# A change to a kernel

A Trainium2 kernel in raw Bass. Each change is traced through the code before it is run; then its result is given, and at the end why.

## The inputs

From the reference program:

~~~python
D_MODEL = 1024
BATCH = 1
SEQ = 512
DEPTH = 1
EPS = 1e-6
D_MIX = D_MODEL
GLA_HEADS = 4
GLA_DK = 64
GLA_DV = 128
GLA_WIDTH = GLA_HEADS * GLA_DV
GLA_QK_WIDTH = GLA_HEADS * GLA_DK
GLA_GATE_RANK = 16
GLA_GATE_NORMALIZER = 16.0
GLA_CHUNK = 64
SSD_HEADS = 8
SSD_HEAD_DIM = 64
SSD_WIDTH = SSD_HEADS * SSD_HEAD_DIM
SSD_GROUPS = 2
SSD_STATE = 64
SSD_CONV = 4
SSD_CHUNK = 128
SSD_BC_WIDTH = SSD_GROUPS * SSD_STATE
SSD_CONV_DIM = SSD_WIDTH + 2 * SSD_BC_WIDTH
IN_SIZES = (GLA_QK_WIDTH, GLA_QK_WIDTH, GLA_WIDTH, GLA_GATE_RANK, GLA_WIDTH,
            SSD_WIDTH, SSD_CONV_DIM, SSD_HEADS)
IN_TOTAL = (2 * GLA_QK_WIDTH + 2 * GLA_WIDTH + GLA_GATE_RANK
            + SSD_WIDTH + SSD_CONV_DIM + SSD_HEADS)
PEER_HEADS = 8
PEER_KEYS = 128
PEER_EXPERTS = PEER_KEYS * PEER_KEYS
PEER_TOPK = 16
PEER_DQ = 256
PEER_HALF = PEER_DQ // 2
PEER_BLOCK = 128
DEPTH_2 = 2
CHUNK = 64
N_A_LAYERS = DEPTH_2 // 2
N_B_LAYERS = DEPTH_2 - N_A_LAYERS
GMLP_BLOCK = 128
LN_EPS = 1e-5
def setup_inputs(seed=0):
    out = dict(first_inputs(seed))
    for name, value in second_inputs(seed + 1).items():
        if name != "x":
            out[name + "_2"] = value
    return out
def setup_inputs(seed=0):
    import zlib
    import numpy as np
    out = dict(_drawn_inputs(seed))
    spreads = {}
    factors = {'gla_norm_w': 3.313,
     'a_ln_b_2': 6.16,
     'ssd_conv_b': 3.333,
     'ssd_norm_w': 4.134,
     'norm_ffn_w': 3.382}
    for name, (base, spread) in spreads.items():
        noise = np.random.default_rng([zlib.crc32(name.encode()), seed]).standard_normal(out[name].shape)
        drawn = base * np.exp(spread * noise) if base else spread * noise
        out[name] = jnp.asarray(drawn.astype(out[name].dtype))
    for name, factor in factors.items():
        out[name] = (out[name] * factor).astype(out[name].dtype)
    return out
~~~

## The kernel

This version passes the check below. Parts that the changes do not touch are left out, as marked.

~~~python
import numpy as np
import concourse.bass as bass
from concourse import mybir
from contextlib import ExitStack
F32 = mybir.dt.float32
F32R = mybir.dt.float32r
I32 = mybir.dt.int32
U32 = mybir.dt.uint32
BF16 = mybir.dt.bfloat16
F16 = mybir.dt.float16
ALU = mybir.AluOpType
ACT = mybir.ActivationFunctionType
# ... lines 13 to 27 left out
for _name, _k in (("mix", 8), ("ffn", 8), ("fin", 8), ("g2", 64), ("kv", 8), ("glab", 2), ("glan", 1),
# ... lines 29 to 32 left out
IN_A, IN_V, IN_Z, IN_G, W_OUT, W_Q, W_U, W_V = 0, 11, 15, 19, 23, 31, 47, 175
A_V, A_U, A_O, F0, W_K, W_V2, W_Q2, W_O2, F1, NT = 303, 311, 319, 327, 391, 399, 407, 415, 423, 487
LIN = (0, 1, 2, 3, 4)
XS = {"in": "DDDDDDDD", "out": "DDDDDDDD", "q": 16 * "D", "av": "DDDDDDDD", "ao": "PDPDPDPD", "up0": 16 * "D",
      "k": 16 * "D", "q2": "DDDDDDDD", "o2": "PPPPPPDD", "up1": 16 * "D"}
SUMS = (("in", 8), ("s0", 2), ("s1", 2), ("q", 8), ("fin", 8), ("av", 8),
        ("mo", 8), ("up0", 8), ("f0", 8), ("k", 8), ("o2", 8), ("up1", 8), ("f1", 8))
KEPT = ("in", "av", "up0", "k", "up1")
# ... lines 41 to 44 left out
        self.i, self.n, self.sq, self.add, self.sb, self.rs, self.kept, self.spr = i, n, sq, add, sb, rs, kept, spr
        self.hf = hf
def sum_counts():
    out, i, sq, add, sb, rs, kept, spr, hf = {}, 0, 0, 0, 0, 0, 0, 0, 0
# ... lines 49 to 51 left out
        i, sq, add, sb, hf = i + 1 + two, sq + n + 2 * two, add + max(0, n - 2 - two), sb + n - 1, hf + 2 * two
# ... lines 53 to 55 left out
def build_program(nc, A, out):
# ... lines 57 to 65 left out
    hT = sb("hT", [128, 8, T])
# ... lines 67 to 84 left out
    fing = sb("fing", [128, 8])
# ... lines 86 to 182 left out
    at = ExitStack()
    kTs = sb("kTs", [128, 8, T], scope=at)
    qTs = sb("qTs", [128, 8, T], scope=at)
    vs = sb("vs", [128, 4, 1024], scope=at)
    sc_ = sb("sc_", [128, 4, 1280], scope=at)
    pt = sb("pt", [128, 2, 1280], scope=at)
    mx = sb("mx", [128, 4, 3, 4], scope=at)
    at.close()
# ... lines 191 to 206 left out
    s_xt, s_xh, s_xlp, s_xld = sem("s_xt"), sem("s_xh"), sem("s_xlp"), sem("s_xld")
# ... lines 208 to 224 left out
    U_POOL = [W_U + n for n in range(4, SEC0 + 4)]
    U_POOL += [W_U + SEC0 + 10 * tc + h + 4 for tc in range(4) for h in range(8)]
    U_TURNS = [n for n in range(W_U + 4, W_U + 128) if (n in U_POOL) != (n - 1 in U_POOL) and n > W_U + 4]
# ... lines 228 to 233 left out
    def split_hi(act, n):
        if n >= NT:
            return
        act.wait_ge(s_wd[n % 4], 16 * (n // 4 + 1))
        if n >= 4:
            act.wait_ge(s_wuse, n - 3)
        act.activation(wh[:, n % 4, :], wraw[:, n % 4, :], ACT.Copy).then_inc(s_wh, 1)
    def split_lo(pool, n):
        if n >= NT:
            return
        if n in (4, W_Q + 2, W_Q + 4, A_V + 1, A_V + 2, A_V + 4, F0 + 2, F0 + 4, W_K, W_K + 4, F1 + 2, F1 + 4) or n in U_TURNS:
            pool.wait_ge(s_wl, n)
        pool.wait_ge(s_wh, n + 1)
        pool.tensor_tensor(wl[:, n % 4, :], wraw[:, n % 4, :], wh[:, n % 4, :].bitcast(F32),
                           ALU.subtract).then_inc(s_wl, 1)
    freed = {}
    def bank_free(pe, b):
        if b in freed:
            pe.wait_ge(*freed[b])
    def three(pe, o, ah, al, bh, bl, start, stop):
        pe.matmul(o, ah, bh, start=start, stop=False)
        pe.matmul(o, ah, bl, start=False, stop=False)
        return pe.matmul(o, al, bh, start=False, stop=stop)
    turn = {"n": 2}
    def lin_banks(k):
        b = [LIN[(turn["n"] + i) % 5] for i in range(k)]
        turn["n"] += k
        return b
    B_INA = [0, 1, 2, 3, 4, 0, 1, 2, 3, 0, 1]
    B_TOK4 = [0, 1, 2, 3]
    B_OUT = [4, 5, 6, 0, 1, 2, 3, 4, 0, 1]
    B_Q = lin_banks(16)
    B_U = lin_banks(128)
    B_AU, B_AO = lin_banks(8), lin_banks(10)
# ... lines 268 to 278 stand in the diff
        per = kcs // 8
        i = 0
        while i < len(ms):
            group = list(first) if i == 0 and first else [ms[i]]
            for g in group:
                bank_free(pe, banks[g])
            halves = i == 0 and per == 1 and x is not None and len(x) == 16
            if halves:
                first_halves(pe, tile0, group, banks, x, beside, late)
            for q in range(0 if halves else per):
                for g in group:
                    pe.wait_ge(s_wl, tile0 + per * g + q + 1)
                for k in range(8):
                    kc = 8 * q + k
                    if i == 0 and x is not None:
                        pe.wait_ge(*x[kc])
                    for g in group:
                        s = (tile0 + per * g + q) % 4
                        cs = slice(k * 128, k * 128 + 128)
                        mm = three(pe, ps[banks[g]][:, t0:T], wh[:, s, cs], wl[:, s, cs], xh[:, kc, t0:T],
                                   xl[:, kc, t0:T], kc == 0, kc == kcs - 1)
                        if k == 7:
                            mm.then_inc(s_wuse, 1)
                    if each is not None:
                        each(group[-1], kc)
            if halves and late is not None:
                group.append(late)
            for g in group:
                freed[banks[g]] = done(g)
            i += len(group)
    def first_halves(pe, tile0, group, banks, x, beside, late):
        def chunk(g, hf, kc):
# ... lines 311 to 313 left out
            mm = three(pe, ps[banks[g]][:, ts], wh[:, w, cs], wl[:, w, cs], Xh[:, kc, ts], Xl[:, kc, ts], kc == 0, kc == 7)
            if hf and kc == 7:
                mm.then_inc(s_wuse, 1)
        for hf in range(2):
            for kc in range(8):
# ... lines 319 to 321 left out
                if hf == 0 and beside and kc in beside:
                    beside[kc](pe)
                if hf and late is not None:
                    if kc == 0:
                        bank_free(pe, banks[late])
                    chunk(late, 0, kc)
        if late is not None:
            for kc in range(8):
                chunk(late, 1, kc)
    def last_halves(pe, name, tile0, banks, done, read, root=5, spread=(6, 7), xh=None, xl=None, kcs=8):
        xh, xl = xh or Xh, xl or Xl
        per = kcs // 8
        for hf in range(2):
            ts = HALF[hf]
            for m in (6, 7):
                b = banks[2 * hf + m]
                bank_free(pe, b)
                for kc in range(kcs):
                    n, cs = tile0 + per * m + kc // 8, slice(kc % 8 * 128, kc % 8 * 128 + 128)
                    if hf == 0 and kc % 8 == 0:
                        pe.wait_ge(s_wl, n + 1)
                    mm = three(pe, ps[b][:, ts], wh[:, n % 4, cs], wl[:, n % 4, cs], xh[:, kc, ts], xl[:, kc, ts], kc == 0,
                               kc == kcs - 1)
                    if hf and kc % 8 == 7:
                        mm.then_inc(s_wuse, 1)
                    if hf and m == 6 and kc == per + 1:
                        root_pe(pe, name, root, 0)
                    if hf and m == 6 and kc == per + 5:
                        spread_pe(pe, name, spread[0], read(0), 0)
                if hf == 0:
# ... lines 352 to 359 stand in the diff
            pe.wait_ge(s_wl, n + 1)
            for k in range(2):
                kc = 2 * q + k
                if half == 0:
                    pe.wait_ge(*x[kc])
# ... lines 365 to 370 stand in the diff
                        mm.then_inc(s_wuse, 1)
                    if (kc, tc) in beside:
                        beside[kc, tc](pe)
            if q == 3:
                for tc in range(4):
                    freed[banks[tc]] = done(tc)
            if each is not None:
                each(q)
    def sum_square(act, name, c, src, hf=None):
        a, ts = N[name], slice(0, T) if hf is None else HALF[hf]
        if c == 0:
            act.wait_ge(s_sum, a.i)
            act.activation(sqacc[:, :], src, ACT.Square).then_inc(s_sq, 1)
        else:
            if c >= 3:
                act.wait_ge(s_add, a.add + c - 2)
            act.activation(sqb[:, (a.sb + c - 1) % 2, ts], src, ACT.Square).then_inc(s_sq, 1)
    def sum_add(dve, name, c):
        a = N[name]
        k = a.add + c - 1
        dve.wait_ge(s_sq, a.sq + c + 1)
        dve.wait_ge(s_add, k)
        dve.tensor_tensor(sqacc[:, :], sqacc[:, :], sqb[:, (a.sb + c - 1) % 2, :], ALU.add).then_inc(s_add, 1)
    def blocks_of(hf):
        return range(4) if hf is None else range(2 * hf, 2 * hf + 2)
    def root_pe(pe, name, b, hf=None, at=None):
        a, k = N[name], hf or 0
        if not at:
            bank_free(pe, b)
        parts = [sqacc, sqb[:, (a.sb + a.n - 2) % 2, :]]
        if hf is None:
            pe.wait_ge(s_add, a.add + a.n - 2)
            pe.wait_ge(s_sq, a.sq + a.n)
        else:
            parts.append(sqb[:, (a.sb + a.n - 3) % 2, :])
            pe.wait_ge(s_add, a.add + a.n - 3)
            pe.wait_ge(s_sq, a.sq + a.n + 2 * hf)
        for c in blocks_of(hf) if at is None else (at,):
            cs = slice(c * 128, c * 128 + 128)
            for p, part in enumerate(parts):
                mm = pe.matmul(ps[b][:, c:c + 1], part[:, cs], ones[:, 0:1], start=p == 0, stop=p == len(parts) - 1)
        if at in (None, 3):
            mm.then_inc(s_sum, 1)
            freed[b] = (s_root, a.i + k + 1)
    def root_beside(pe, name, b):
        return lambda m, kc: root_pe(pe, name, b, at=kc - 1) if 1 <= kc <= 4 else None
    def root_wide_pe(pe, name, b):
        a = N[name]
        bank_free(pe, b)
# ... lines 420 to 433 left out
    def root_act(act, name, b, scale, hf=None):
        a, cs = N[name], slice(blocks_of(hf)[0], blocks_of(hf)[-1] + 1)
        act.wait_ge(s_sum, a.i + (hf or 0) + 1)
        act.activation(rst4[:, a.rs, cs], ps[b][:, cs], ACT.Sqrt, bias=epsc[:, 0:1], scale=scale).then_inc(s_root, 1)
# ... lines 438 to 441 left out
    def spread_pe(pe, name, b, read, hf=None):
        a = N[name]
        pe.wait_ge(s_rec, a.i + (hf or 0) + 1)
        bank_free(pe, b)
# ... lines 446 to 470 left out
    def weight(w, i):
        return fing[:, i:i + 1] if w == "fing" else col(w, i)
    def fold_hi(act, name, c, w, i0, hf=None):
        ts = slice(0, T) if hf is None else HALF[hf]
        act.activation(Xh[:, c, ts], hT[:, c, ts], ACT.Identity, scale=weight(w, i0 + c)).then_inc(s_xh, 1)
    def fold_lo(dve, name, c, w, i0, hf=None):
        ts, e = slice(0, T) if hf is None else HALF[hf], c + 8 * (hf or 0)
        dve.wait_ge(s_xh, XH[name][e])
        dve.scalar_tensor_tensor(out=Xl[:, c, ts], in0=hT[:, c, ts], scalar=weight(w, i0 + c), in1=Xh[:, c, ts].bitcast(F32),
                                 op0=ALU.mult, op1=ALU.subtract).then_inc(XL[name][e][0], 1)
# ... lines 481 to 581 left out
    def turn_dt_pe(pe):
# ... lines 583 to 585 left out
        bank_free(pe, b)
# ... lines 587 to 592 left out
    def last_sums_pe(pe):
        b = AUX["acl"]
        pe.wait_ge(s_sd, 2)
        bank_free(pe, b)
# ... lines 597 to 599 left out
    def turn_b_pe(pe):
        b = AUX["bt"]
        pe.wait_ge(s_silu, 1)
        bank_free(pe, b)
# ... lines 604 to 607 left out
    def turn_x_pe(pe, tc):
        b = AUX[f"xd{tc}"]
        pe.wait_ge(s_silu, 6)
        bank_free(pe, b)
# ... lines 612 to 615 left out
    def ssd_scores_pe(pe):
        b = (AUX["sc0"], AUX["sc1"])
        for g in range(2):
            bank_free(pe, b[g])
# ... lines 620 to 627 left out
    def ssd_states_pe(pe):
        pe.wait_ge(s_sx, 4)
        for c in range(3):
            b = AUX[f"st{c}"]
            pe.wait_ge(s_xd, 2 * c + 2)
            bank_free(pe, b)
# ... lines 634 to 638 left out
    def ssd_pair_pe(pe, m):
# ... lines 640 to 645 left out
        bank_free(pe, b)
# ... lines 647 to 657 left out
    def gla_turn_pe(pe):
        pe.wait_ge(s_gd, 6)
        for k in range(2):
            b = AUX[f"kt{k}"]
            bank_free(pe, b)
# ... lines 663 to 668 left out
    def gla_scores_pe(pe):
        for m in range(2):
            b = (AUX[f"am{2 * m}"], AUX[f"am{2 * m + 1}"])
            for i in range(2):
                bank_free(pe, b[i])
# ... lines 674 to 681 left out
    def gla_states_pe(pe, tc):
# ... lines 683 to 685 left out
        for i in range(len(b)):
            bank_free(pe, b[i])
# ... lines 688 to 697 left out
    def gla_use_pe(pe, tc):
# ... lines 699 to 703 left out
        for q in range(2):
            bank_free(pe, b[q])
# ... lines 706 to 719 left out
    def gla_back_pe(pe, tc):
        b = FT[tc]
        pe.wait_ge(s_go, tc + 1)
        bank_free(pe, b)
# ... lines 724 to 727 left out
    def in_pe(pe):
# ... lines 729 to 755 left out
        root_pe(pe, "in", 5)
# ... lines 757 to 761 left out
        for m in range(2):
            b = 7 if m == 0 else 5
            bank_free(pe, b)
# ... lines 765 to 822 left out
    def in_act(act):
# ... lines 824 to 826 left out
        for c in range(8):
            if c % 2 == 0:
                act.wait_ge(s_x[c // 2], 16)
            fold_hi(act, "in", c, "mix", 0)
# ... lines 831 to 840 left out
        root_act(act, "in", 5, 1.0 / 1024)
# ... lines 842 to 1044 left out
    def in_dve(dve):
        dve.wait_ge(s_vec, 16)
        for c in range(8):
            dve.wait_ge(s_x[c // 2], 16)
            fold_lo(dve, "in", c, "mix", 0)
# ... lines 1050 to 1055 left out
        for c in range(1, 7):
            sum_add(dve, "in", c)
# ... lines 1058 to 1196 left out
    def out_pe(pe):
        def part(g, n, kc):
            if n == 0:
                pe.wait_ge(s_wl, W_OUT + g + 1)
                bank_free(pe, B_OUT[g])
# ... lines 1202 to 1207 left out
        for n in range(4):
            pe.wait_ge(*XL["out"][chunks[n]])
            for g in range(3):
                part(g, n, chunks[n])
# ... lines 1212 to 1216 left out
        for n in range(4):
            part(3, n, chunks[n])
        pe.wait_ge(*XL["out"][3])
        for n in range(4, 8):
            for g in range(3):
                part(g, n, chunks[n])
        for n in range(4, 8):
            part(3, n, chunks[n])
# ... lines 1225 to 1228 left out
    def second_root(name, read, root=1, spread=5):
        return {root: lambda pe: root_pe(pe, name, 5, 1), spread: lambda pe: spread_pe(pe, name, 7, read(1), 1)}
    def out_act(act):
# ... lines 1232 to 1241 left out
        root_act(act, "q", 5, 1.0 / 1024, 0)
# ... lines 1243 to 1247 left out
    def out_dve(dve):
        for m in range(6):
            dve.wait_ge(s_wuse, W_OUT + m + 1)
            dve.tensor_tensor(hT[:, m, :], hT[:, m, :], ps[B_OUT[m]][:, :], ALU.add).then_inc(s_ho, 1)
            if m >= 2:
                sum_add(dve, "q", m - 1)
        out_half_dve(dve, 0, 6)
        sum_add(dve, "q", 5)
# ... lines 1256 to 1307 left out
    def query_x_act(act):
        act.wait_ge(s_half, N["q"].hf + 2)
        for hf in range(2):
# ... lines 1311 to 1313 left out
            for c in range(8):
# ... lines 1315 to 1321 left out
                if n == 7:
                    root_act(act, "q", 5, 1.0 / 1024, 1)
    def score_bank(m):
        return 5 + m % 3
    def score_pe(pe, m):
# ... lines 1327 to 1330 left out
        bank_free(pe, b)
# ... lines 1332 to 1336 left out
    def query_pe(pe):
        pe_linear(pe, W_Q, [0, 1, 2], B_Q, XL["q"], lambda g: (s_qe, g + 1), first=(0, 1, 2),
                  beside=second_root("q", q_read, 3, 6))
# ... lines 1340 to 1409 left out
    def second_dve(dve, tc, part):
        k2, n0 = tc % 2, SEC_N * tc
        if part == 0:
# ... lines 1413 to 1419 left out
        if part < 8:
            h, n = part, n0 + 1 + 6 * part
            cf, c2 = cand[:, h % 2, :], cand2[:, h % 2, :]
            c3 = cf.rearrange("p (a b) -> p a b", b=16)
            dve.wait_ge(s_wh, W_U + SEC0 + 10 * tc + h + 5)
# ... lines 1425 to 1439 left out
        if part == 7:
# ... lines 1441 to 1465 left out
        if part == 8:
            equal(0)
            times(0)
        elif part == 9:
            equal(1)
            times(1)
        elif part == 10:
            total(0)
            total(1)
        elif part == 11:
# ... lines 1476 to 1495 left out
    def gate_pe(pe, i):
        k, j = i // 8, i % 8
        b = gate_bank(i // 4)
        if i % 4 == 0:
            bank_free(pe, b)
# ... lines 1501 to 1507 left out
    def up_pe(pe):
# ... lines 1509 to 1514 left out
        for m in range(128):
            pe_linear(pe, W_U, [m], B_U, None, lambda g: (s_gl, g + 1), t0=SP, each=each)
            if m in TURN:
                tc = TURN[m]
                b = gate_bank(tc)
                pe.wait_ge(s_sec, SEC_N * (tc + 1))
                bank_free(pe, b)
                for w in range(3):
                    mm = pe.transpose(ps[b][:, w * 128:(w + 1) * 128], slot[:, tc % 2, w, :], ident[:, :])
                mm.then_inc(s_itp, 1)
                freed[b] = (s_it, 3 * tc)
            if m == ROWTURN:
                x3 = fetch[0].rearrange("p (c t) -> p c t", t=128)
                pe.wait_ge(s_rsum, 128 // SP)
                for half in range(2):
                    b = 6 + half
                    bank_free(pe, b)
                    for c in range(4):
                        mm = pe.transpose(ps[b][:, c * 128:(c + 1) * 128], x3[:, 4 * half + c, :], ident[:, :])
                    mm.then_inc(s_rtp, 1)
                    freed[b] = (s_rx, half + 1)
    def gate_half(i):
        return (i // BW + NB) % 2, i % BW
    def gate_copy(act, q):
        half, at = gate_half(4 * q)
        block = 4 * q // BW
        act.wait_ge(s_gm, 4 * q + 4)
        if q == 0:
            act.wait_ge(s_it, 9)
        if block >= 2:
            act.wait_ge(s_gst, 16 * 16 * (block - 1))
        act.activation(gb[:, half, :, at:at + 4], ps[gate_bank(q)][:, :].rearrange("p (t i) -> p i t", t=4),
# ... lines 1547 to 1557 stand in the diff
            if m in EXPS:
                tc = EXPS[m]
                g = slot[:, tc % 2, 2, :]
                act.wait_ge(s_sec, SEC_N * tc + 50)
                act.activation(g, g, ACT.Exp).then_inc(s_secx, 1)
            if m in TURN:
                tc = TURN[m]
                act.wait_ge(s_itp, tc)
                ts = slice(tc * 128 - SP, tc * 128 + 128 - SP)
                if tc > 1:
                    act.wait_ge(s_iob, tc + 1)
                act.activation(gr[:, :], ps[gate_bank(tc)][:, 256:384], ACT.Copy).then_inc(s_it, 1)
                act.activation(gT[:, 0, ts], ps[gate_bank(tc)][:, 256:384], ACT.Copy).then_inc(s_it, 1)
                act.activation(iT[:, :, ts], ps[gate_bank(tc)][:, 0:256].rearrange("p (w t) -> p w t", w=2),
                               ACT.Copy).then_inc(s_it, 1)
            if m == ROWTURN:
                for half in range(2):
                    act.wait_ge(s_rtp, half + 1)
                    act.activation(xrow[:, half * 512:(half + 1) * 512], ps[6 + half][:, :],
                                   ACT.Copy).then_inc(s_rx, 1)
            if m >= 126:
                hh_act(act, m - 126)
    def up_dve(dve):
        for m in range(128):
            if W_U + m + 4 not in U_POOL:
                split_lo(dve, W_U + m + 4)
            if m >= 126:
                h_lo(dve, m - 126)
            if m == ROWSUM:
                x3 = fetch[0].rearrange("p (c t) -> p c t", t=128)
# ... lines 1588 to 1592 left out
            for tc, part in SEC.get(m, ()):
                second_dve(dve, tc, part)
# ... lines 1595 to 1635 left out
    def up_pool(pool):
        for n in range(4, SEC0 + 4):
            split_lo(pool, W_U + n)
        for tc in range(4):
# ... lines 1640 to 1644 left out
            for h in range(8):
                pool.wait_ge(s_sec, SEC_N * tc + 2 + 6 * h)
                split_lo(pool, W_U + SEC0 + 10 * tc + h + 4)
# ... lines 1648 to 1667 left out
    def up_sp(sp):
        for m in range(128):
            load_w(sp, W_U + m + 8)
# ... lines 1671 to 1716 left out
    s_vm, s_hp, s_tok = sem("s_vm"), sem("s_hp"), sem("s_tok")
# ... lines 1718 to 1721 left out
    def down_bank(half, tc):
        return 3 * half + tc
    B_BACK = (6, 7, 0, 1, 2, 3, 4, 5)
    VM = {("a", 0, 0): 1, ("a", 0, 1): 2, ("a", 0, 2): 3, ("a", 1, 0): 4, ("a", 1, 1): 5}
    VM.update({("d", dc): 6 + dc for dc in range(8)})
    def down_copy(half, tc):
        return vgt[:, 1:4, :].rearrange("p a t -> p (a t)")[:, (3 * half + tc) * 512:(3 * half + tc + 1) * 512]
    def down_three(pe, half, tc, m, start, stop):
        w, ts, cs = (W_V + m) % 4, slice(tc * 128, tc * 128 + 128), slice(half * 512, half * 512 + 512)
        return three(pe, ps[down_bank(half, tc)][:, :], Hh[:, m % 3, ts], Hl[:, m % 3, ts], wh[:, w, cs], wl[:, w, cs], start,
                     stop)
    def down_last_pe(pe, half, tc):
        for m in (126, 127):
            mm = down_three(pe, half, tc, m, False, m == 127)
            if (half, tc) == (1, 2):
                mm.then_inc(s_wuse, 1)
        if (half, tc) != (1, 2):
            mm.then_inc(s_vm, 1)
        freed[down_bank(half, tc)] = (s_tok, 3 * half + tc + 1)
    def down_back_pe(pe, half, tc):
        pe.wait_ge(s_tok, 3 * half + tc + 1)
        for c in range(4):
            b = B_BACK[4 * half + c]
            if tc == 0:
                bank_free(pe, b)
            pe.transpose(ps[b][:, SP + tc * 128:SP + tc * 128 + 128], down_copy(half, tc)[:, c * 128:(c + 1) * 128], ident[:, :])
    def down_fold_pe(pe, half):
        if half == 0:
            pe.wait_ge(s_va, SP)
            pe.wait_ge(s_hid, 1 + 128 // SP)
        for dc in range(4 * half, 4 * half + 4):
            b = B_BACK[dc]
# ... lines 1754 to 1767 stand in the diff
        pe.wait_ge(s_hl, 128)
        for tc in range(3):
            down_last_pe(pe, 0, tc)
        down_back_pe(pe, 0, 0)
        down_last_pe(pe, 1, 0)
        down_back_pe(pe, 0, 1)
        down_last_pe(pe, 1, 1)
        down_back_pe(pe, 0, 2)
        down_fold_pe(pe, 0)
        down_last_pe(pe, 1, 2)
        for tc in range(3):
            down_back_pe(pe, 1, tc)
        down_fold_pe(pe, 1)
    FOLD = foldI if SP < 128 else ident[:, :]
    def down_act(act):
        act.wait_ge(s_dot, SP)
        act.activation(hid[:, :], hid[:, :], ACT.Gelu).then_inc(s_hid, 1)
        for m in range(128):
            if m + 2 < 128:
                hh_act(act, m + 2)
            if m < 126:
                split_hi(act, W_V + m + 4)
        warm_sqrt(act)
        act.wait_ge(s_fing, 1)
        act.wait_ge(s_va, SP)
        def copy(half, tc):
            if (half, tc) == (1, 2):
                act.wait_ge(s_wuse, W_V + 128)
            else:
                act.wait_ge(s_vm, VM["a", half, tc])
            act.activation(down_copy(half, tc), ps[down_bank(half, tc)][:, :], ACT.Copy).then_inc(s_tok, 1)
        for half, tc in ((0, 0), (0, 1), (0, 2), (1, 0), (1, 1)):
# ... lines 1800 to 1812 stand in the diff
        root_act(act, "fin", 5, 1.0 / 1024)
        split_hi(act, A_V + 3)
    def down_dve(dve):
        for m in range(128):
            if m + 3 < 128:
                h_mul(dve, m + 3)
            if m + 2 < 128:
                h_lo(dve, m + 2)
            if m + 4 < 129:
                split_lo(dve, W_V + m + 4)
            if m == 2:
                dve.wait_ge(s_hid, 1)
                dve.wait_ge(s_gsp, 16 * (128 // SP))
                dve.tensor_tensor(hid[:, :], hid[:, :], gsp[:, :], ALU.mult).then_inc(s_hid, 1)
                if SP < 128:
                    dve.wait_ge(s_wuse, W_V)
                    dve.tensor_tensor(foldI, ident[:, 0:SP], ident[:, SP:2 * SP], ALU.add).then_inc(s_hid, 1)
                dve.tensor_tensor(fing[:, :], vec[:, COLS["fin"]:COLS["fin"] + 8], vec[:, COLS["g2"]:COLS["g2"] + 8],
                                  ALU.mult).then_inc(s_fing, 1)
            for k in VADD.get(m, ()):
                dve.wait_ge(s_vg[k % 4], 16 * (k // 4 + 1))
                if k == 0:
                    dve.wait_ge(s_hid, 2)
                    dve.tensor_scalar(va, vg[0], hid[:, 0:1], None, ALU.mult).then_inc(s_va, 1)
                else:
                    dve.wait_ge(s_va, k)
                    dve.scalar_tensor_tensor(out=va, in0=vg[k % 4], scalar=hid[:, k:k + 1], in1=va, op0=ALU.mult,
                                             op1=ALU.add).then_inc(s_va, 1)
        for dc in range(8):
            dve.wait_ge(s_vm, VM["d", dc])
            dve.tensor_tensor(hT[:, dc, :], hT[:, dc, :], ps[B_BACK[dc]][:, :], ALU.add).then_inc(s_hp, 1)
# ... lines 1844 to 1855 stand in the diff
            if c == 5:
                root_dve(dve, "fin")
    def down_pool(pool):
        pool.wait_ge(s_wuse, W_V)
        for k in range(SP):
            if k >= 4:
                pool.wait_ge(s_va, k - 3)
            pool.indirect_dma_start(out=vg[k % 4], out_offset=None, in_=A["v"],
                                    in_offset=bass.IndirectOffsetOnAxis(ap=idx[:, k:k + 1], axis=0)).then_inc(s_vg[k % 4], 16)
        split_lo(pool, A_V + 1)
    def down_sp(sp):
        for m in range(128):
            load_w(sp, W_V + m + 8)
            if m + 6 < 128 and m % 2 == 0:
                load_lg(sp, (m + 6) // 2)
            if m + NL + 2 < 128:
# ... lines 1872 to 1878 stand in the diff
        for c in range(8):
            act.wait_ge(s_fin, c + 1)
            sum_square(act, "av", c, hT[:, c, :])
    def fin_dve(dve):
        a = N["fin"]
        dve.wait_ge(s_spr, a.spr + 1)
        for c in range(8):
            dve.scalar_tensor_tensor(out=hT[:, c, :], in0=hT[:, c, :], scalar=col("fin", c), in1=ps[4][:, :],
                                     op0=ALU.mult, op1=ALU.mult).then_inc(s_fin, 1)
            if c == 1:
                split_lo(dve, A_V + 3)
            if c >= 2:
                sum_add(dve, "av", c - 1)
    def both_roots_dve(dve):
        a = N["av"]
        dve.wait_ge(s_root, a.i + 1)
        dve.reciprocal(rst4[:, a.rs, :], rst4[:, a.rs, :]).then_inc(s_fing, 1)
        dve.wait_ge(s_fing, 2)
        dve.tensor_tensor(rst4[:, a.rs, :], rst4[:, a.rs, :], rst4[:, N["fin"].rs, :], ALU.mult).then_inc(s_rec, 1)
    s_ld, s_ws = sem("s_ld"), sem("s_ws")
    s_lst, s_ln, s_lna = sem("s_lst"), sem("s_ln"), sem("s_lna")
    s_ue, s_ug = sem("s_ue"), sem("s_ug")
    s_gg, s_gt = sem("s_gg"), sem("s_gt")
    s_mo = sem("s_mo")
    def gmlp_sp(sp):
        sp.wait_ge(s_hp, 8)
        sp.dma_start(lngb[:, :, :], A["rows"]).then_inc(s_ld, 16)
        sp.dma_start(wsT[:, :, :], A["wsT"]).then_inc(s_ld, 16)
        for n in range(A_V + 8, A_O + 16):
            load_w(sp, n)
    def gmlp_pool(pool):
        for n in range(A_V + 4, A_V + 8):
            split_lo(pool, n)
        pool.wait_ge(s_ld, 32)
        pool.wait_ge(s_wl, A_V + 8)
        pool.memset(wsT[64:128, :, 0:64], 0.0).then_inc(s_ws, 1)
        pool.wait_ge(s_ws, 1)
        for n in range(A_V + 8, A_U + 11):
            split_lo(pool, n)
        for c in range(0, 8, 2):
            pool.wait_ge(s_gt, 2 * c + 2)
            x_lo(pool, "ao", c, mo[:, c, :])
            if c == 2:
                split_lo(pool, A_O + 3)
        for n in range(A_O + 4, A_O + 10):
            split_lo(pool, n)
    GATING = {4: (0, 1), 5: (2, 3), 6: (4, 5), 7: (6, 7)}
    def gating_pe(pe, g):
        b = 5 + g % 3
        if g == 0:
            pe.wait_ge(s_ws, 1)
            pe.wait_ge(s_ln, 20)
        bank_free(pe, b)
        for n in range(4):
            mm = pe.matmul(ps[b][:, n * 128:(n + 1) * 128], vn[:, n, g * 128:(g + 1) * 128], wsT[:, g, :], start=True,
                           stop=True)
        mm.then_inc(s_gg, 1)
# ... lines 1936 to 1942 stand in the diff
            if m == 0:
                spread_pe(pe, "av", 5, (s_kept, N["av"].kept + 1))
            for g in GATING.get(m, ()):
                gating_pe(pe, g)
        pe_linear(pe, A_O, list(range(6)), B_AO, XL["ao"], lambda g: (s_mo, g + 1), first=(0, 1, 2))
        last_halves(pe, "mo", A_O, B_AO, lambda g: (s_mo, g + 1), hg_read("mo"))
# ... lines 1949 to 1955 stand in the diff
                for n in range(A_V + 8, A_V + 12):
                    split_hi(act, n)
            act.wait_ge(s_rec, a.i + 1)
            act.wait_ge(s_wuse, A_V + 4 * half + 4)
            for tc in range(4):
                act.activation(vn[:, tc, half * 512:(half + 1) * 512], ps[B_TOK[half][tc]][:, :],
                               ACT.Gelu_apprx_tanh, scale=RS4[:, tc:tc + 1]).then_inc(s_tok, 1)
        for tc in range(4):
            act.wait_ge(s_ln, 5 * tc + 1)
            if tc == 0:
                act.wait_ge(s_const, C_LEPS)
            act.activation(ag[:, tc, 1:2], ag[:, tc, 1:2], ACT.Sqrt, bias=leps[:, 0:1]).then_inc(s_lna, 1)
        def gelu(m):
            act.wait_ge(s_ue, m + 1)
            act.activation(uT[:, m, :], tmpb[:, m % 4, :], ACT.Gelu_apprx_tanh).then_inc(s_ug, 1)
        for m in range(7):
            split_hi(act, A_U + m + 4)
            gelu(m)
        act.wait_ge(s_wuse, A_O)
        for c in range(8):
            act.wait_ge(s_gt, 2 * c + 2)
            x_hi(act, "ao", c, mo[:, c, :])
            if c == 1:
                gelu(7)
            if c == 3:
                split_hi(act, A_O + 3)
        for n in range(4, 7):
            split_hi(act, A_O + n)
        for m in range(6):
            if m >= 3:
# ... lines 1986 to 1993 left out
        root_act(act, "mo", 5, 1.0 / 1024, 0)
        split_hi(act, F0 + 2)
        last(1, 6)
        fold_norm_act(act, "up0", "g2", 16, A_O + 8,
                      {1: lambda: last(1, 7), 2: lambda: split_hi(act, F0 + 3),
                       4: lambda: root_act(act, "mo", 5, 1.0 / 1024, 1)}, F0)
    def last_act(act, name, tile0, banks, dst, s, hf, m):
        ts, b = HALF[hf], banks[2 * hf + m]
# ... lines 2002 to 2004 left out
    def gmlp_dve(dve):
        both_roots_dve(dve)
        for half in range(2):
# ... lines 2008 to 2024 left out
        spread_keep_dve(dve, "av", 5)
        dve.wait_ge(s_kept, N["av"].kept + 1)
# ... lines 2027 to 2038 left out
        for m in range(1, 6):
            sum_add(dve, "mo", m)
        root_dve(dve, "mo", 0)
        add_norm_dve(dve, "mo", uT, 8, "up0", "g2", 16, norm_beside(dve, "mo", F0), s_mo)
        for c in range(1, 7):
            sum_add(dve, "up0", c)
# ... lines 2045 to 2057 left out
    def add_norm_dve(dve, name, src, i0, nxt=None, w=None, w0=0, beside={}, copied=None):
        a = N[name]
        for hf in range(2):
# ... lines 2061 to 2064 left out
            for c in range(8):
# ... lines 2066 to 2069 left out
                if nxt and c:
                    fold_lo(dve, nxt, c - 1, w, w0, hf)
                if nxt and c == 7:
                    fold_lo(dve, nxt, 7, w, w0, hf)
                if hf == 0 and c in beside:
                    beside[c]()
# ... lines 2076 to 2078 left out
    def fold_norm_act(act, name, w, i0, used, beside, tile0):
        before = {"up0": "mo", "k": "f0", "up1": "o2"}[name]
# ... lines 2081 to 2084 left out
        for hf in range(2):
            if hf:
                act.wait_ge(s_wuse, used)
            for c in range(8):
                act.wait_ge(s_hg, HG[before] + 16 * hf + 2 * c + 2)
                fold_hi(act, name, c, w, i0, hf)
                if hf == 0 and c in beside:
                    beside[c]()
# ... lines 2093 to 2108 left out
    def ffn_pe(pe, layer):
        up, sq_ = "up0" if layer == 0 else "up1", "f0" if layer == 0 else "f1"
        for half in range(2):
# ... lines 2112 to 2115 left out
            if half == 0:
                pe_linear(pe, t0, [0, 1, 2, 3], bu, XL[up], done, first=(0, 1, 2),
                          beside=second_root(*(("mo", hg_read("mo")) if layer == 0 else ("o2", hg_read("o2")))), late=3)
# ... lines 2119 to 2128 left out
        if layer:
            root_pe(pe, sq_, 5, 1)
            spread_pe(pe, sq_, 7, hg_read(sq_)(1), 1)
    def ffn_act(act, layer):
        up, sq_ = "up0" if layer == 0 else "up1", "f0" if layer == 0 else "f1"
        for half in range(2):
# ... lines 2135 to 2137 left out
            if half == 0:
                split_hi(act, t0 + 7)
                root_act(act, up, 5, 1.0 / 1024)
# ... lines 2141 to 2162 left out
        root = lambda hf: root_act(act, sq_, 5, 1.0 / 1024, hf)
# ... lines 2164 to 2180 left out
    def ffn_dve(dve, layer):
# ... lines 2182 to 2185 left out
        for half in range(2):
# ... lines 2187 to 2204 left out
            if half:
                for m in range(6):
# ... lines 2207 to 2209 left out
                    if m >= 2:
                        sum_add(dve, sq_, m - 1)
# ... lines 2212 to 2217 left out
        sum_add(dve, sq_, 5)
        last(0, 7)
        root_dve(dve, sq_, 0)
        if layer == 0:
# ... lines 2222 to 2230 left out
            for c in range(1, 7):
                sum_add(dve, "k", c)
        else:
# ... lines 2234 to 2236 left out
            add_norm_dve(dve, sq_, fo, 56, beside={0: lambda: last(1, 6), 7: second_7})
# ... lines 2238 to 2244 left out
    S_A, S_B, S_O = (0, 1), (2, 3), 6
    READ = ((0, 3, 0, 0), (1, 3, 1, 0), (0, 2, 2, 0), (0, 0, 2, 384), (0, 1, 0, 0), (1, 2, 3, 0), (1, 0, 3, 384),
            (1, 1, 1, 0))
# ... lines 2248 to 2251 left out
            sp.wait_ge(s_fl[0], 32)
        if p >= 2:
            sp.wait_ge(s_scr, 8 * (p - 1))
        sp.dma_start(bias_of(p), A["relb"][2 * p:2 * p + 2, :, :].rearrange("h p t -> p h t")).then_inc(s_bd[p % 2], 16)
    def att_sp(sp):
        for n in range(W_K + 8, W_V2 + 16):
            load_w(sp, n)
        bias_sp(sp, 0)
        bias_sp(sp, 1)
        for m in range(8):
            load_w(sp, W_Q2 + m + 8)
            if 1 <= m <= 6:
                bias_sp(sp, m + 1)
        for n in range(W_O2 + 8, W_O2 + 16):
            load_w(sp, n)
    def bias_pool(pool, p):
        pool.wait_ge(s_bd[p % 2], 16 * (p // 2 + 1))
        pool.memset(bias_of(p)[0:64, :, 448:512], -1e30).then_inc(s_bm, 1)
        pool.wait_ge(s_bm, p + 1)
    def att_pool(pool):
        for n in range(W_K + 4, W_V2 + 12):
            split_lo(pool, n)
        bias_pool(pool, 0)
        bias_pool(pool, 1)
        for m in range(8):
            split_lo(pool, W_Q2 + m + 4)
            pool.wait_ge(s_wl, W_Q2 + m + 5)
            if 1 <= m <= 6:
                bias_pool(pool, m + 1)
        for c in range(6):
# ... lines 2282 to 2293 stand in the diff
            n = 128 * (I + 1)
            for i in range(2):
                r = 64 * i
                mm = pe.matmul(ps[banks[i]][:, o:o + n], qTs[r:r + 64, p, I * 128:(I + 1) * 128], kTs[r:r + 64, p, 0:n],
                               start=True, stop=True)
        mm.then_inc(s_asp, 1)
        for i in range(2):
            freed[banks[i]] = (s_scr, 8 * p + ((1, 2), (4, 7), (5, 8))[part][i])
    def att_scores_dve(dve, p):
        dve.wait_ge(s_bm, p + 1)
        if p >= 2:
# ... lines 2305 to 2310 stand in the diff
                                     accum_out=mx[:, j, 0, I:I + 1]).then_inc(s_scr, 1)
            if I == 1:
                dve.wait_ge(s_scr, 8 * p + k + 1)
                dve.tensor_scalar(mx[:, j, 1, :], mx[:, j, 0, :], -1.0, None, ALU.mult).then_inc(s_neg, 1)
    def att_exp_act(act, p, heads=(0, 1)):
        for i in heads:
            j = 2 * (p % 2) + i
            act.wait_ge(s_neg, 2 * p + i + 1)
            for I in range(4):
                n = 128 * (I + 1)
                act.activation(sc_[:, j, OFF[I]:OFF[I] + n], sc_[:, j, OFF[I]:OFF[I] + n], ACT.Exp,
                               bias=mx[:, j, 1, I:I + 1], accum_out=mx[:, j, 2, I:I + 1]).then_inc(s_ex, 1)
    def att_weights_dve(dve, p):
        for i in range(2):
            h, j = 2 * p + i, 2 * (p % 2) + i
            dve.wait_ge(s_ex, 4 * h + 4)
            dve.reciprocal(mx[:, j, 2, :], mx[:, j, 2, :]).then_inc(s_wt, 1)
            dve.wait_ge(s_wt, 5 * h + 1)
            for I in range(4):
                n = 128 * (I + 1)
                dve.tensor_scalar(sc_[:, j, OFF[I]:OFF[I] + n], sc_[:, j, OFF[I]:OFF[I] + n], mx[:, j, 2, I:I + 1], None,
                                  ALU.mult).then_inc(s_wt, 1)
    ATT_TURN = ((0, ((0, 0),)), (0, ((1, 0), (3, 384))), (1, ((0, 0),)), (1, ((1, 0), (3, 384))), (None, ((2, 0), (2, 256))))
    def turn_bank(p, k):
        return ((4, 5, 2, 3) if p < 7 else (4, 5, 0, 1))[k % 4]
    def att_turn_pe(pe, p):
        for k, (i, blocks) in enumerate(ATT_TURN):
            b = turn_bank(p, k)
            bank_free(pe, b)
            if k in (0, 2):
                pe.wait_ge(s_wt, 5 * (2 * p + i) + 5)
            for n, (J, o) in enumerate(blocks):
                j = 2 * (p % 2) + (n if i is None else i)
                for I in range(J, 4):
                    mm = pe.transpose(ps[b][:, o + (I - J) * 128:o + (I - J + 1) * 128],
                                      sc_[:, j, OFF[I] + J * 128:OFF[I] + (J + 1) * 128], ident[:, :])
            mm.then_inc(s_tp, 1)
            freed[b] = (s_pd, 2 * p + k // 2 + 1) if k % 2 else (s_pa, 3 * p + k // 2 + 1)
    def att_turned_act(act, p, beside={}):
        for k in (0, 2, 4):
# ... lines 2351 to 2359 left out
            if k in beside:
                beside[k]()
# ... lines 2362 to 2367 left out
    def att_values_pe(pe, p, Js=(0, 1, 2, 3)):
        if Js[0] == 0:
            bank_free(pe, S_O)
# ... lines 2371 to 2389 left out
    def o2_part_pe(pe, gs, kcs):
        for kc in kcs:
            pe.wait_ge(*XL["o2"][kc])
            for g in gs:
                if kc == 0:
                    pe.wait_ge(s_wl, W_O2 + g + 1)
                    bank_free(pe, B_O2[g])
# ... lines 2397 to 2401 left out
    def att_pe(pe):
        pe_linear(pe, W_K, [0, 1, 2, 3], B_K, XL["k"], lambda g: (s_ke, g + 1), first=(0, 1, 2),
                  beside=second_root("f0", hg_read("f0")), late=3)
        pe_linear(pe, W_K, [4], B_K, None, lambda g: (s_ke, g + 1))
        pe_linear(pe, W_K, [5], B_K, None, lambda g: (s_ke, g + 1), each=root_beside(pe, "k", 5))
        spread_pe(pe, "k", 7, (s_kept, N["k"].kept + 1))
        pe_linear(pe, W_K, [6, 7], B_K, None, lambda g: (s_ke, g + 1))
        for half in range(2):
            pe_linear_tok(pe, W_V2, half, B_V2[half], XL["k"], lambda tc, half=half: (s_ve, 4 * half + tc + 1))
        query = lambda m: pe_linear(pe, W_Q2, [m], B_Q2, XL["q2"] if m == 0 else None, lambda g: (s_qq, g + 1))
        query(0)
        for part in range(3):
            att_scores_pe(pe, 0, part)
# ... lines 2415 to 2430 left out
    def att_act(act):
        a = N["k"]
        split_hi(act, W_K + 7)
        root_act(act, "k", 5, 1.0 / 1024)
# ... lines 2435 to 2437 left out
        for half in range(2):
            def value(tc):
                act.activation(vs[:, tc, half * 512:(half + 1) * 512], ps[B_V2[half][tc]][:, :], ACT.Copy,
                               scale=RS4[:, tc:tc + 1]).then_inc(s_ve, 1)
            for q in range(4):
# ... lines 2443 to 2446 left out
                if half == 1:
                    fold_hi(act, "q2", 2 * q, "g2", 32)
                    fold_hi(act, "q2", 2 * q + 1, "g2", 32)
# ... lines 2450 to 2483 left out
        root_act(act, "o2", 5, 1.0 / 1024, 0)
        split_hi(act, F1 + 2)
        last(1, 6)
        fold_norm_act(act, "up1", "g2", 48, F1,
                      {1: lambda: last(1, 7), 2: lambda: split_hi(act, F1 + 3),
                       4: lambda: root_act(act, "o2", 5, 1.0 / 1024, 1)}, F1)
    def att_dve(dve):
# ... lines 2491 to 2493 left out
        for m in range(8):
            dve.wait_ge(s_wuse, W_K + m + 1)
            scaled(dve, kTs[:, m, :], B_K[m], s_ke)
        for c in range(8):
            dve.wait_ge(s_wuse, W_V2 + 4 + c // 2 + 1)
            fold_lo(dve, "q2", c, "g2", 32)
        def queries(m):
            dve.wait_ge(s_wuse, W_Q2 + m + 1)
            dve.scalar_tensor_tensor(out=qTs[:, m, :], in0=ps[B_Q2[m]][:, :], scalar=0.125, in1=RS, op0=ALU.mult,
# ... lines 2503 to 2514 left out
        for m in range(1, 6):
            sum_add(dve, "o2", m)
        root_dve(dve, "o2", 0)
        add_norm_dve(dve, "o2", kTs, 40, "up1", "g2", 48, norm_beside(dve, "o2", F1), s_oe)
        for c in range(1, 7):
            sum_add(dve, "up1", c)
# ... lines 2521 to 2600 left out
def _layout(v):
# ... lines 2602 to 2604 left out
    at = np.cumsum([0, 256, 256, 512, 16, 512, 512, 768, 8])
    q, k, vv, gl, go, z, xbc, dt = (w[:, at[i]:at[i + 1]] for i in range(8))
# ... lines 2607 to 2657 left out
~~~

## The check

Each version is built for the chip and then run in the instruction-level simulator with its race detector on. The run must end, and the outputs must be finite and agree with the reference within bounds. A version can fail by a data race, a semaphore race, a deadlock, NaN or inf, wrong values, a read of memory that it has not written, or a refusal by the build. The simulator fills memory that was never written with NaN and refuses most reads of bytes that still belong to an earlier tile.

## Change 1, to the kernel above

~~~diff
--- before.py
+++ after.py
@@ -268,11 +268,11 @@
     B_FU = {0: lin_banks(5) + [6, 5] + lin_banks(25), 1: None}
     B_FD = {0: lin_banks(18), 1: None}
     B_K = lin_banks(5) + [6, 5] + lin_banks(1)
-    B_Q2 = [7] * 8
+    B_Q2 = [3] + [7] * 7
     B_O2 = [7, 2, 3, 0, 1, 4, 3, 0, 1, 2]
     B_FU[1], B_FD[1] = lin_banks(5) + [6, 5] + lin_banks(25), lin_banks(18)
     B_TOK = [[6, 7, 0, 1], [2, 3, 4, 5]]
-    B_V2 = [[0, 1, 2, 3], [7, 4, 5, 6]]
+    B_V2 = [[b for b in range(4) if b != B_K[7]] + [b for b in range(4) if b == B_K[7]], [7, 4, 5, 6]]
     def pe_linear(pe, tile0, ms, banks, x, done, xh=None, xl=None, kcs=8, t0=0, each=None, first=(),
                   beside=None, late=None):
         xh, xl = xh or Xh, xl or Xl
@@ -352,8 +352,6 @@
                     mm.then_inc(s_half, 1)
                 freed[b] = done(2 * hf + m)
     def pe_linear_tok(pe, tile0, half, banks, x, done, each=None, beside={}):
-        for b in banks:
-            bank_free(pe, b)
         for q in range(4):
             n = tile0 + 4 * half + q
             s = n % 4
@@ -365,6 +363,8 @@
                 for tc in range(4):
                     ts = slice(tc * 128, tc * 128 + 128)
                     ws = slice(k * 512, k * 512 + 512)
+                    if kc == 0:
+                        bank_free(pe, banks[tc])
                     mm = three(pe, ps[banks[tc]][:, :], Xh[:, kc, ts], Xl[:, kc, ts], wh[:, s, ws], wl[:, s, ws],
                                kc == 0, kc == 7)
                     if (k, tc) == (1, 3):
@@ -1547,11 +1547,14 @@
                        ACT.Copy, scale=1.0 / GSCALE).then_inc(s_gb, 1)
     def up_act(act):
         for m in range(128):
-            split_hi(act, W_U + m + 4)
+            if m < 127:
+                split_hi(act, W_U + m + 4)
             act.wait_ge(s_wuse, W_U + m + 1)
             if m >= NL:
                 act.wait_ge(s_gas[m % NL], 16 * (m // NL))
             act.activation(gl[:, m % NL, :], ps[B_U[m]][:, SP:T], ACT.Gelu).then_inc(s_gl, 1)
+            if m == 127:
+                split_hi(act, W_U + m + 4)
             if m in GMUL:
                 gate_copy(act, 2 * GMUL[m])
                 gate_copy(act, 2 * GMUL[m] + 1)
@@ -1754,14 +1757,14 @@
             pe.matmul(ps[b][:, 0:SP], va[:, dc * 128:(dc + 1) * 128], FOLD, start=True, stop=True).then_inc(s_vm, 1)
             freed[b] = (s_hp, dc + 1)
     def down_pe(pe):
-        for b in range(6):
-            bank_free(pe, b)
         for m in range(126):
             n = W_V + m
             pe.wait_ge(s_wl, n + 1)
             pe.wait_ge(s_hl, m + 1)
             for half in range(2):
                 for tc in range(3):
+                    if m == 0:
+                        bank_free(pe, down_bank(half, tc))
                     mm = down_three(pe, half, tc, m, m == 0, False)
             mm.then_inc(s_wuse, 1)
         pe.wait_ge(s_wl, W_V + 128)
@@ -1800,13 +1803,15 @@
             copy(half, tc)
         for dc in range(8):
             act.wait_ge(s_hp, dc + 1)
+            if dc == 1:
+                fold_hi(act, "av", 1, "fing", 0)
             sum_square(act, "fin", dc, hT[:, dc, :])
             if dc == 0:
                 fold_hi(act, "av", 0, "fing", 0)
                 copy(1, 2)
             if dc == 3:
-                fold_hi(act, "av", 1, "fing", 0)
-        for c in range(2, 8):
+                fold_hi(act, "av", 2, "fing", 0)
+        for c in range(3, 8):
             fold_hi(act, "av", c, "fing", 0)
             if c == 4:
                 split_hi(act, A_V + 2)
@@ -1844,12 +1849,13 @@
             if dc == 3:
                 dve.wait_ge(s_fing, 1)
                 fold_lo(dve, "av", 0, "fing", 0)
+                fold_lo(dve, "av", 1, "fing", 0)
                 sum_add(dve, "fin", 1)
-                sum_add(dve, "fin", 2)
-        fold_lo(dve, "av", 1, "fing", 0)
-        for c in range(3, 7):
+        for c in range(2, 7):
             sum_add(dve, "fin", c)
-        for c in range(2, 8):
+            if c == 3:
+                fold_lo(dve, "av", 2, "fing", 0)
+        for c in range(3, 8):
             fold_lo(dve, "av", c, "fing", 0)
             if c == 3:
                 split_lo(dve, A_V + 2)
@@ -1872,7 +1878,7 @@
                 load_la(sp, m + NL + 2)
     s_fin = sem("s_fin")
     def fin_beside():
-        beside = {(2, tc): (lambda pe, tc=tc: root_pe(pe, "fin", 5, at=tc)) for tc in range(4)}
+        beside = {(2 + (tc + 1) // 4, (tc + 1) % 4): (lambda pe, tc=tc: root_pe(pe, "fin", 5, at=tc)) for tc in range(4)}
         beside[3, 2] = lambda pe: spread_pe(pe, "fin", 4, (s_fin, 8))
         return beside
     def fin_act(act):
@@ -1936,7 +1942,7 @@
         freed[b] = (s_gt, 2 * g + 1)
     def gmlp_pe(pe):
         pe_linear_tok(pe, A_V, 0, B_TOK[0], XL["av"], lambda tc: (s_tok, 6 + tc + 1), beside=fin_beside())
-        root_pe(pe, "av", 2)
+        root_pe(pe, "av", 5)
         pe_linear_tok(pe, A_V, 1, B_TOK[1], None, lambda tc: (s_tok, 10 + tc + 1))
         for m in range(8):
             pe_linear(pe, A_U, [m], B_AU, None, lambda g: (s_ue, g + 1))
@@ -1949,7 +1955,7 @@
     def gmlp_act(act):
         for n in range(A_V + 4, A_V + 8):
             split_hi(act, n)
-        root_act(act, "av", 2, 1.0 / 1024)
+        root_act(act, "av", 5, 1.0 / 1024)
         a = N["av"]
         for half in range(2):
             if half:
@@ -2282,12 +2288,14 @@
             x_lo(pool, "o2", c, qTs[:, c, :])
         for n in range(W_O2 + 4, W_O2 + 10):
             split_lo(pool, n)
+    def last_banks(p):
+        return S_A if p else (4, 5)
     def att_scores_pe(pe, p, part):
         if part == 0:
             pe.wait_ge(s_qq, p + 1)
             if p == 0:
                 pe.wait_ge(s_ke, 8)
-        banks = S_B if part == 1 else S_A
+        banks = S_B if part == 1 else last_banks(p) if part == 2 else S_A
         for b in banks:
             bank_free(pe, b)
         for I, o in (((3, 0),), ((2, 0), (0, 384)), ((1, 0),))[part]:
@@ -2305,6 +2313,8 @@
             dve.wait_ge(s_tp, 5 * (p - 2) + 5)
         for k, (i, I, b, o) in enumerate(READ):
             n, j = 128 * (I + 1), 2 * (p % 2) + i
+            if I == 1:
+                b = last_banks(p)[i]
             dve.wait_ge(s_asp, 3 * p + (1, 1, 2, 2, 3, 2, 2, 3)[k])
             dve.tensor_tensor_reduce(out=sc_[:, j, OFF[I]:OFF[I] + n], in0=ps[b][:, o:o + n],
                                      in1=bias_of(p)[:, i, 512 - n:512], scale=1.0, scalar=NEG, op0=ALU.add, op1=ALU.max,
~~~

### Trace

1. The diff, hunk by hunk.
 - `B_Q2` starts with bank 3, and `B_V2[0]` is reordered to put `B_K[7]` last.
 - `pe_linear_tok` moves `bank_free` to `kc == 0`, one call per bank.
 - `up_act` moves the `m == 127` split after the Gelu.
 - `down_pe` moves `bank_free` on banks 0 to 5 inside `m == 0`.
 - `down_act` and `down_dve` reorder the folds into `Xh`/`Xl` chunks 1 and 2 against the "fin" sums (`s_xh`, `s_add`, `s_sq`).
 - `fin_beside` moves the root columns to (2,1), (2,2), (2,3), (3,0).
 - The "av" root moves from bank 2 to bank 5, in both PE and ACT.
 - Pair 0's third score part moves from banks (0,1) to (4,5), on writer and reader.

2. Bank tables. `turn` starts at 2. After `B_Q` it is 18, after `B_U` 146, after `B_AU` and `B_AO` 164, after `B_FU[0]` (30 taken) 194, after `B_FD[0]` 212. `B_K` is 2,3,4,0,1, then 6,5, then 217 % 5 = 2. So `B_K[7] = 2` and `B_V2[0] = [0,1,3,2]`, which are four distinct banks. The writer uses `banks[tc]` and the printed reader `ps[B_V2[half][tc]]`, so both follow the new order.

3. Query 0 in bank 3. Could it overwrite a value tile? `freed[3]` is `(s_ve, 3)`, from tc=2 of half 0, and `pe_linear` waits on it. The reader takes `ps[B_Q2[m]]`. Then `freed[3] = (s_qq, 1)`, and score part 1 on `S_B` calls `bank_free(3)`. Query 1 goes to bank 7, whose entry is `(s_ve, 5)` from `B_V2[1][0]`. Each change of owner has a wait.

4. Pair 0, part 2, in banks 4 and 5. The entries before it are `(s_ve, 6)` and `(s_ve, 7)`. The DVE reads at `I == 1` are k=4 (i=0) and k=7 (i=1), replaced by `last_banks(p)[i]`, that is 4 and 5. Completion is `s_scr` 5 and 8, matching `(5, 8)[i]`. Bank 0 keeps `(s_scr, 1)` and bank 1 `(s_scr, 2)`. Does pair 0 read them later? Only k=0 and k=1 read them now, so pair 1's part 0 may enter. `att_turn_pe(0)` takes bank 4 after `s_scr` 5 and bank 5 after 8. `s_asp` thresholds are unchanged.

5. `pe_linear_tok`. At q=0, k=0, each tc calls `bank_free(banks[tc])` immediately before its first matmul. For A_V half 0 the banks 6,7,0,1 wait for `s_hp` 1,2,3,4. PE runs its matmuls in program order, so later waits on the same queue lose nothing. For V2 half 0, bank 2 waits for `(s_ke, 8)` at tc=3. DVE's key scaling needs nothing from the value matmuls in the printed lines.

6. `down_pe`. `down_bank(half, tc)` runs 0 to 5 in loop order, each freed before its m=0 matmul. No bank is skipped.

7. `up_act`, m=127. The split is of n = W_U+131 = W_V+3 and waits for `s_wuse >= W_V`; the Gelu in front waits for `W_U+128`, which is the same number. Could DVE's `split_lo` of that tile stall something the Gelu needs? The PE tile 127 needs `s_wl` W_U+128 and an older `s_gl`. The Gelu's `s_gas` wait concerns an earlier slot's DMA. `hh_act(1)` still follows the split, as before. No cycle appears.

8. Sums and folds in `down_act`/`down_dve`. ACT at dc=0 squares, folds 0, then `copy(1, 2)` waits for PE tile W_V+127, which needs no DVE fold. At dc=1 it waits for `s_hp` 2 and folds 1. DVE at dc=3 does `fold_lo` 0 and 1, then sum 1. ACT's square 3 waits for sum 1, and `fold_hi` 1 is already behind it, so no cycle. Square 4 waits for sum 2, now after DVE's dc=7 add. That add needs PE's second fold, which needs `copy(1, 2)`, already passed. DVE's sum 3 needs square 3, and `fold_lo` 2 needs the `fold_hi` just behind square 3. Sums 4, 5, 6 alternate with squares as before. `sqb` slots: square 3 reuses slot 1's parity after sum 1, and square 4 after sum 2.

9. Order of fold counts. ACT produces 0,1,2,3,...,7 and DVE the same, so `XH["av"]` and `XL["av"]` counts keep their order. `fold_lo` 1 reads `hT` chunk 1 that DVE itself added; the `s_xh` wait follows ACT's `s_hp >= 2`, so that same-engine read is ordered.

10. Does `fold_hi` 2 or `fold_lo` 1 hit storage still used by the down phase? `down_copy` uses `vgt[:, 1:4]`, which is 3072 columns, and the pool's `s_wuse >= W_V` wait hints at shared storage. If `vgt` covers `Xl`, chunk 1 lies in slot 0, outside the copies. If it covers `Xh`, chunk 2 is copy (0,0), whose transpose precedes `s_hp` 4. Where `va` and `foldI` live is in left-out lines; if they lay in `Xh` chunk 2, the fold at dc=3 could meet PE's second fold. No printed line shows that placement.

11. Root of "fin". Column 3 now follows the (3,0) matmul, which waits for `XL["av"][3]`. DVE folds 3 before `root_dve` at c=5, and ACT reaches `root_act` after all `fold_hi` calls, none waiting on PE's root. `split_lo(A_V + 2)` at c=3 waits for ACT's split at c=4, which waits only for a load and earlier `s_wuse`. The spread at (3,2) still follows column 3. `bank_free(5)` at `at=0` is still called, with `(s_hp, 8)`. The PSUM page of the Trainium skill says `first_mm` clears bits and not data, so finished columns survive.

12. "av" root in bank 5. Entry is `(s_root, fin.i + 1)`, waited on. `root_act` reads bank 5 too. Half 1 uses banks 2,3,4,5. Bank 5 at tc=3 waits for the av root. ACT first does splits A_V+4 to A_V+7, the last needing `s_wuse` A_V+4, complete with half 0. So ACT reaches the root without needing half 1. Bank 2 has only `(s_hp, 5)`, and nothing printed uses it between. Bank 4 waits for `(s_fin, 8)`.

13. Weighing. Every moved bank has a wait from its last reader, and the wait chains have no cycle. The riskiest new access is `fold_hi(act, "av", 2, ...)` at dc=3, ordered by `act.wait_ge(s_hp, dc + 1)`; only hidden aliasing could spoil it. The forecast is that the version passes.

Verdict before the run: it passes the check (chance of passing: 84 in 100).

### Result

The version passed the check.

## Why change 1 passed

A near version failed with a data race:

~~~text
RaceCondition: Single-core race (core 0)
READ(hT) without proper synchronization with prior op WRITE(hT) which is DVE instruction #2016, but this READ is only synchronized with DVE instructions through #2015.
Prior Instruction I-11022 : DVE TensorTensor wait:S[s_vm]>=7 out=[dt.float32@hT_set+512:[[4096, 128], [1, 512]]] in=[dt.float32@hT_set+512:[[4096, 128], [1, 512]], dt.float32@ps7_set:[[512, 128], [1, 512]]] op=AluOpType.add  update:S[s_hp]++1
[cut]
~~~

From that version to this one:

~~~diff
--- before.py
+++ after.py
@@ -1804,9 +1804,10 @@
         for dc in range(8):
             act.wait_ge(s_hp, dc + 1)
+            if dc == 1:
+                fold_hi(act, "av", 1, "fing", 0)
             sum_square(act, "fin", dc, hT[:, dc, :])
             if dc == 0:
                 fold_hi(act, "av", 0, "fing", 0)
                 copy(1, 2)
-                fold_hi(act, "av", 1, "fing", 0)
             if dc == 3:
                 fold_hi(act, "av", 2, "fing", 0)
~~~

The easiest place to break is the early fold of chunk 1 on ACT. `fold_hi(act, "av", 1, "fing", 0)` reads `hT[:, 1, :]`, which DVE updates in its dc=1 trip of `dve.tensor_tensor(hT[:, dc, :], ...).then_inc(s_hp, 1)`. In this version the fold sits under `if dc == 1:`, after `act.wait_ge(s_hp, dc + 1)`, so ACT has waited for `s_hp` 2, the increment of exactly that add.

The near version placed the same fold in the `dc == 0` branch, after `copy(1, 2)`. ACT had then waited only for `s_hp` 1. `copy(1, 2)` waits for `s_wuse`, a PE count, which does not order DVE's second add.

The message fits. The prior write waits for `S[s_vm]>=7`, which is `VM["d", 1]`. It writes `hT_set+512`, chunk 1, reads `ps7_set`, which is `B_BACK[1]`, and increments `s_hp`. The read was ordered only through the DVE instruction before it. The reader is cut from the message, but the move of this `fold_hi` is the only difference between the two versions, and with it the race is gone; DVE's `fold_lo` 1 reads the same chunk but waits for this `fold_hi`'s `s_xh`, so the reader met first is that `fold_hi`.

The rule comes from the code and the message: a read of chunk c of `hT` needs `s_hp` at c + 1. The fold of chunk 2 at dc=3 has `s_hp` 4, one more than it needs.

The trace in hindsight. The forecast was right. Step 8 decided it with "At dc=1 it waits for `s_hp` 2 and folds 1", and step 9 used the same wait for DVE's `fold_lo` 1. Step 13 ranked the chunk 2 fold as riskiest, while the near version broke on chunk 1, which steps 8 and 9 had closed. The bank table, the `s_scr`, `s_ve` and `s_hp` entries and the split of `W_V+3` recount correctly. Step 10 rested on left-out placements of `vgt`, `va` and `foldI`. The pass shows that the simulator found no conflict there, but not where those buffers lie. It settles nothing about a run on the chip.

To carry over. When a read of one chunk moves earlier in a loop whose wait counts chunks, check that the wait already passed reaches that chunk's own increment; a wait on the semaphore of an engine other than the writer in between, such as `s_wuse` here, does not supply it unless waits, direct or through other engines, had ordered that signal after the write.
